# Rescheduling of the packed q/k rotary round trip, the accumulating weight loads of the a_v product and their G2 buffer, and the first index-score accumulation

A Trainium2 kernel in Tile, reviewed for correctness before it was run.

## The reference

~~~python
import jax, jax.numpy as jnp
from jax import lax
import numpy as np
D_MODEL = 1024
BATCH = 1
SEQ = 512
DEPTH = 1
CHUNK = 128
A_GROUPS = 8
A_WIDTH = 1024
A_GROUP_DIM = A_WIDTH // A_GROUPS
N_HEADS = 8
N_KV_HEADS = 2
HEAD_DIM = 128
IDX_HEADS = 8
IDX_DIM = 64
TOPK_MAX = 256
Q_BLOCK = 128
ROPE_THETA = 500000.0
ROT_DIM = HEAD_DIM // 4
IDX_ROT_DIM = IDX_DIM // 4
D_FF = -(-8 * D_MODEL // (3 * 256)) * 256
EPS = 1e-6
NEG_INF = -1e30
IN_SIZES = (A_WIDTH, A_WIDTH, N_HEADS * HEAD_DIM, N_KV_HEADS * HEAD_DIM,
            N_KV_HEADS * HEAD_DIM, IDX_HEADS * IDX_DIM, IDX_DIM, IDX_HEADS,
            D_MODEL, D_MODEL)
IN_COLS = sum(IN_SIZES)
kernel_name = "hybrid_gated_gmlp_dsa_block"
def rms_norm(x, g):
    xf = x.astype(jnp.float32)
    y = xf * lax.rsqrt(jnp.mean(xf * xf, axis=-1, keepdims=True) + EPS)
    return (y * g.astype(jnp.float32)).astype(x.dtype)
def layer_norm(x, g, b):
    xf = x.astype(jnp.float32)
    mu = jnp.mean(xf, axis=-1, keepdims=True)
    var = jnp.mean(jnp.square(xf - mu), axis=-1, keepdims=True)
    y = (xf - mu) * lax.rsqrt(var + EPS)
    return (y * g.astype(jnp.float32) + b.astype(jnp.float32)).astype(x.dtype)
def partial_rope(x, pos, rot_dim):
    inv_freq = ROPE_THETA ** (-jnp.arange(0, rot_dim, 2, dtype=jnp.float32) / rot_dim)
    ang = pos.astype(jnp.float32)[..., None] * inv_freq
    cos = jnp.cos(ang)[:, :, None, :]
    sin = jnp.sin(ang)[:, :, None, :]
    xr = x[..., :rot_dim].astype(jnp.float32)
    x1, x2 = xr[..., : rot_dim // 2], xr[..., rot_dim // 2:]
    rot = jnp.concatenate([x1 * cos - x2 * sin, x2 * cos + x1 * sin], axis=-1)
    return jnp.concatenate([rot.astype(x.dtype), x[..., rot_dim:]], axis=-1)
def chunked_gmlp(u, v, w_s, b_s, ln_g, ln_b):
    bsz, s, _ = u.shape
    n = s // CHUNK
    v = layer_norm(v, ln_g, ln_b).reshape(bsz, n, CHUNK, A_GROUPS, A_GROUP_DIM)
    mask = jnp.tril(jnp.ones((CHUNK, CHUNK), dtype=w_s.dtype))
    mixed = jnp.einsum('gts,bnsgc->bntgc', w_s * mask, v) + b_s.T[None, None, :, :, None]
    return u * mixed.reshape(bsz, s, A_WIDTH)
def dsa_attention(q, k, v, qi, ki, wi):
    bsz, s = q.shape[0], q.shape[1]
    top_k = min(TOPK_MAX, s // 4)
    n_blocks = s // Q_BLOCK
    key_pos = jnp.arange(s)
    ki32 = ki.astype(jnp.float32)
    gather = jax.vmap(lambda kk, ii: kk[ii])
    def block(i):
        start = i * Q_BLOCK
        qb = lax.dynamic_slice_in_dim(q, start, Q_BLOCK, axis=1)
        qib = lax.dynamic_slice_in_dim(qi, start, Q_BLOCK, axis=1).astype(jnp.float32)
        wib = lax.dynamic_slice_in_dim(wi, start, Q_BLOCK, axis=1).astype(jnp.float32)
        qpos = start + jnp.arange(Q_BLOCK)
        causal = key_pos[None, :] <= qpos[:, None]
        logits = jnp.einsum('bthd,bsd->bths', qib, ki32) * (IDX_DIM ** -0.5)
        score = jnp.einsum('bth,bths->bts', wib * (IDX_HEADS ** -0.5), jax.nn.relu(logits))
        score = jnp.where(causal[None], score, -jnp.inf)
        sel_score, sel_idx = lax.top_k(score, top_k)
        valid = jnp.isfinite(sel_score)
        k_sel = gather(k, sel_idx).astype(jnp.float32)
        v_sel = gather(v, sel_idx).astype(jnp.float32)
        qg = qb.reshape(bsz, Q_BLOCK, N_KV_HEADS, N_HEADS // N_KV_HEADS, HEAD_DIM)
        att = jnp.einsum('btgrd,btkgd->btgrk', qg.astype(jnp.float32), k_sel) * (HEAD_DIM ** -0.5)
        att = jnp.where(valid[:, :, None, None, :], att, NEG_INF)
        p = jax.nn.softmax(att, axis=-1)
        o = jnp.einsum('btgrk,btkgd->btgrd', p, v_sel).astype(q.dtype)
        return o.reshape(bsz, Q_BLOCK, N_HEADS * HEAD_DIM)
    out = lax.map(block, jnp.arange(n_blocks))
    return out.transpose(1, 0, 2, 3).reshape(bsz, s, N_HEADS * HEAD_DIM)
def hybrid_layer(x, c, positions, w_ada, b_ada, norm1_g, w_in, gmlp_ln_g, gmlp_ln_b,
                 gmlp_w_s, gmlp_b_s, idx_k_ln_g, idx_k_ln_b, w_proj_a, w_proj_b, w_out,
                 norm2_g, w_ffn_in, w_ffn_out):
    bsz, s, _ = x.shape
    mod = jax.nn.silu(c) @ w_ada + b_ada
    shift1, scale1, gate1, shift2, scale2, gate2 = [m[:, None, :] for m in jnp.split(mod, 6, axis=-1)]
    h = rms_norm(x, norm1_g) * (1.0 + scale1) + shift1
    z = h @ w_in
    split_points = []
    acc = 0
    for sz in IN_SIZES[:-1]:
        acc += sz
        split_points.append(acc)
    a_u, a_v, q, k, v, qi, ki, wi, g_a, g_b = jnp.split(z, split_points, axis=-1)
    y_a = chunked_gmlp(jax.nn.gelu(a_u), jax.nn.gelu(a_v), gmlp_w_s, gmlp_b_s, gmlp_ln_g, gmlp_ln_b)
    q = partial_rope(q.reshape(bsz, s, N_HEADS, HEAD_DIM), positions, ROT_DIM)
    k = partial_rope(k.reshape(bsz, s, N_KV_HEADS, HEAD_DIM), positions, ROT_DIM)
    v = v.reshape(bsz, s, N_KV_HEADS, HEAD_DIM)
    qi = partial_rope(qi.reshape(bsz, s, IDX_HEADS, IDX_DIM), positions, IDX_ROT_DIM)
    ki = layer_norm(ki, idx_k_ln_g, idx_k_ln_b)
    ki = partial_rope(ki[:, :, None, :], positions, IDX_ROT_DIM)[:, :, 0, :]
    y_b = dsa_attention(q, k, v, qi, ki, wi)
    merged = jax.nn.sigmoid(g_a) * (y_a @ w_proj_a) + jax.nn.sigmoid(g_b) * (y_b @ w_proj_b)
    x = x + gate1 * (merged @ w_out)
    h2 = rms_norm(x, norm2_g) * (1.0 + scale2) + shift2
    f_g, f_u = jnp.split(h2 @ w_ffn_in, 2, axis=-1)
    x = x + gate2 * ((jax.nn.silu(f_g) * f_u) @ w_ffn_out)
    return x
def setup_inputs(seed: int = 0) -> dict:
    key = jax.random.key(seed)
    ks = jax.random.split(key, 24)
    f32 = jnp.float32
    nrm = lambda k_, shape, scale: jax.random.normal(k_, shape, f32) * scale
    d = D_MODEL
    x = jax.random.normal(ks[0], (BATCH, SEQ, d), f32)
    c = jax.random.normal(ks[1], (BATCH, d), f32)
    offset = jax.random.randint(ks[2], (BATCH, 1), 0, 1024, dtype=jnp.int32)
    positions = offset + jnp.arange(SEQ, dtype=jnp.int32)[None, :]
    return {
        "x": x,
        "c": c,
        "positions": positions,
        "w_ada": nrm(ks[3], (DEPTH, d, 6 * d), 0.5 * d ** -0.5),
        "b_ada": nrm(ks[4], (DEPTH, 6 * d), 0.02),
        "norm1_g": 1.0 + nrm(ks[5], (DEPTH, d), 0.02),
        "w_in": nrm(ks[6], (DEPTH, d, IN_COLS), d ** -0.5),
        "gmlp_ln_g": 1.0 + nrm(ks[7], (DEPTH, A_WIDTH), 0.02),
        "gmlp_ln_b": nrm(ks[8], (DEPTH, A_WIDTH), 0.02),
        "gmlp_w_s": nrm(ks[9], (DEPTH, A_GROUPS, CHUNK, CHUNK), 0.5 * CHUNK ** -0.5),
        "gmlp_b_s": 1.0 + nrm(ks[10], (DEPTH, A_GROUPS, CHUNK), 0.02),
        "idx_k_ln_g": 1.0 + nrm(ks[11], (DEPTH, IDX_DIM), 0.02),
        "idx_k_ln_b": nrm(ks[12], (DEPTH, IDX_DIM), 0.02),
        "w_proj_a": nrm(ks[13], (DEPTH, A_WIDTH, d), A_WIDTH ** -0.5),
        "w_proj_b": nrm(ks[14], (DEPTH, N_HEADS * HEAD_DIM, d), (N_HEADS * HEAD_DIM) ** -0.5),
        "w_out": nrm(ks[15], (DEPTH, d, d), d ** -0.5),
        "norm2_g": 1.0 + nrm(ks[16], (DEPTH, d), 0.02),
        "w_ffn_in": nrm(ks[17], (DEPTH, d, 2 * D_FF), d ** -0.5),
        "w_ffn_out": nrm(ks[18], (DEPTH, D_FF, d), D_FF ** -0.5),
        "final_norm_g": 1.0 + nrm(ks[19], (d,), 0.02),
    }
def reference(x, c, positions, w_ada, b_ada, norm1_g, w_in, gmlp_ln_g, gmlp_ln_b,
              gmlp_w_s, gmlp_b_s, idx_k_ln_g, idx_k_ln_b, w_proj_a, w_proj_b, w_out,
              norm2_g, w_ffn_in, w_ffn_out, final_norm_g):
    for l in range(DEPTH):
        x = hybrid_layer(x, c, positions, w_ada[l], b_ada[l], norm1_g[l], w_in[l],
                         gmlp_ln_g[l], gmlp_ln_b[l], gmlp_w_s[l], gmlp_b_s[l],
                         idx_k_ln_g[l], idx_k_ln_b[l], w_proj_a[l], w_proj_b[l], w_out[l],
                         norm2_g[l], w_ffn_in[l], w_ffn_out[l])
    return rms_norm(x, final_norm_g)
_drawn_inputs = setup_inputs
def setup_inputs(seed=0):
    import zlib
    import numpy as np
    out = dict(_drawn_inputs(seed))
    spreads = {}
    factors = {'b_ada': 2.858,
     'norm1_g': 8.0,
     'gmlp_ln_g': 8.0,
     'gmlp_ln_b': 8.0,
     'gmlp_b_s': 8.0,
     'idx_k_ln_g': 8.0,
     'idx_k_ln_b': 8.0,
     'norm2_g': 8.0,
     'final_norm_g': 2.837}
    for name, (base, spread) in spreads.items():
        noise = np.random.default_rng([zlib.crc32(name.encode()), seed]).standard_normal(out[name].shape)
        drawn = base * np.exp(spread * noise) if base else spread * noise
        out[name] = __import__('jax').numpy.asarray(drawn.astype(out[name].dtype))
    for name, factor in factors.items():
        out[name] = (out[name] * factor).astype(out[name].dtype)
    return out
~~~

## The kernel before

This version passed the check below.

Parts that the change does not touch are left out, as marked.

~~~python
import math
from collections import deque
from contextlib import ExitStack
import concourse.bass as bass
import concourse.tile as tile
from concourse import mybir
from concourse._compat import with_exitstack
F32 = mybir.dt.float32
F32R = mybir.dt.float32r
I32 = mybir.dt.int32
AF = mybir.ActivationFunctionType
OP = mybir.AluOpType
AX = mybir.AxisListType
S = 512
D = 1024
DFF = 2816
EPS = 1e-6
MAGIC = 12582912.0
TWO_PI = (6.28125, 0.0019350051879882812, 3.019813448190689e-07, 1.0253131677018246e-11)
FILL = -3.0e38
TAKEN = -3.39e38
NEG = -1e30
KZ = ([0, 1, 2, 3, 4, 5, 6, 7, 12, 13, 20], [8, 9, 10, 11, 16, 17, 18, 19, 14, 15, 21])
NZ = 6
# ... lines 25 to 45 left out
def block_kernel(ctx: ExitStack, tc: tile.TileContext, x, x_t, w_in,
# ... lines 47 to 49 left out
    T, V, A, P, SY = nc.tensor, nc.vector, nc.scalar, nc.gpsimd, nc.sync
    ctx.enter_context(tc.manual_schedule())
    tiny = ctx.enter_context(tc.tile_pool(name="tiny", bufs=1))
    base = ctx.enter_context(tc.tile_pool(name="base", bufs=1))
    psum = ctx.enter_context(tc.tile_pool(name="psum", bufs=1, space=bass.MemoryType.PSUM))
# ... lines 55 to 66 left out
    HOME = {f"S2_{k}": 192 * (1 - k % 2) for k in range(8)} | {"E2": 0, "E3": 192, "E4": 0, "E7": 192, "E1": 0}
    def at_line(pool, tag, dims, dt, name, off=0):
        n = math.prod(dims)
        pad = 256 if tag == "E6" else (256 - HOME[tag]) % 256 or 192 if tag in HOME else 0
        t = pool.tile([128, n + pad // 4], dt, name=name, tag=tag, bufs=1)
# ... lines 72 to 75 left out
    def bank(k, name="bank"):
        return (two[0] if k > 5 else psum).tile([128, 512], F32, name=name, tag=f"b{k}", bufs=1)
    def f(ap):
        return ap.bitcast(F32)
    def rows_bcast(vec, n):
        return bass.AP(tensor=vec.tensor, offset=vec.offset, ap=[[0, 128], [1, n]])
    def mm3(o, wl, rl, start, stop, **kw):
        (wh, wlo), (rh, rlo) = wl, rl
        T.matmul(o, wh, rh, start=start, stop=False, **kw)
# ... lines 85 to 88 left out
    RAWB = 3
# ... lines 90 to 98 left out
    def issue(i):
# ... lines 100 to 106 left out
        elif e["kind"] == "m" and e["mid"]:
            raw = mid.tile([128, 1024], F32, name="mraw", tag=e["mid"], bufs=1)
        else:
            raw = base.tile([128, 1024], F32, name="raw", tag="raw", bufs=RAWB)
# ... lines 111 to 119 left out
    def prep(i):
# ... lines 121 to 125 left out
        if e["where"] is None:
            hi = base.tile([128, 1024], F32R, name="hi", tag="hi", bufs=3)
            lo = base.tile([128, 1024], F32R, name="lo", tag="lo", bufs=3)
# ... lines 129 to 138 left out
        chunk[i] = (e["view"](hi), e["view"](lo))
    def ensure(upto):
        upto = min(upto, len(stream) - 1, st["limit"] - 1)
        while True:
# ... lines 143 to 153 left out
    def room(i):
# ... lines 155 to 162 left out
        return sum(p["kind"] == "w" or not (p["early"] or p["mid"]) for p in pend) < RAWB
    def get(i, ahead=2):
        k = wseq.index(i)
        ensure(wseq[min(k + ahead, len(wseq) - 1)])
        return chunk[i]
    cols = tiny.tile([128, 80], F32, name="cols")
# ... lines 169 to 173 left out
    ident = tiny.tile([128, 128], F32, name="ident")
    mid_stack = ExitStack()
    mid = mid_stack.enter_context(tc.tile_pool(name="mid", bufs=1))
    csb = base.tile([128, D], F32, name="csb", tag="csb", bufs=1)
    crow = mid.tile([128, D], F32, name="crow", tag="A0", bufs=1)[0:1]
    pack = mid.tile([128, 195], F32, name="pack", tag="A2", bufs=1)
    SY.dma_start(pack, small)
    A.dma_start(crow, c_row)
    vmid = mid_stack.enter_context(tc.tile_pool(name="vmid", bufs=1))
# ... lines 183 to 185 left out
    base.tile([128, 16], F32, name="fill")
    def s2pair(k, dt=F32R, name="s2"):
        return at_line(base, f"S2_{k}", (2, S), dt, f"{name}{k}")
    G1 = tiny.tile([128, 2, 8], F32, name="G1")
    Gc = tiny.tile([128, 2, 16], F32, name="Gc")
    gcol = tiny.tile([128, 32], F32, name="gcol")
    gturn = tiny.tile([128, 32], F32, name="gturn")
    half_sum = tiny.tile([128, 48], F32, name="half_sum")
    dram = ctx.enter_context(tc.tile_pool(name="dram", bufs=1, space=bass.MemoryType.DRAM))
    grow = [dram.tile([1, D], F32, name=f"grow{g}") for g in range(2)]
# ... lines 196 to 245 left out
    W_Q = [group(w_in, 3584 + 256 * g) for g in range(2)]
    W_VKI = [add_w(w_in, kts, ((3328, 256), (4096, 72)), 328) for kts in ([0, 1, 2], [3, 4, 5], [6, 7])]
# ... lines 248 to 255 left out
    W_AU = [group(w_in, 256 * g, pool=2) for g in range(4)]
    W_GA, W_PA = [], []
# ... lines 258 to 260 left out
    W_GB = [group(w_in, 5192 + 256 * g, pool=2 * (g == 1), mods=mm_ if g else None, nm=(g > 1, 1), mraw=False)
# ... lines 262 to 266 left out
    W_PB = [group(w_pb, 256 * g, mods=mm_, nm=((0, 1), (1, 1), (1, 0), (0, 0))[g], mraw="k_hi") for g in range(4)]
    W_O = [add_w(w_o, [k0, k0 + 1], 512 * h, 512, V, where) for h, k0, where in
# ... lines 269 to 271 left out
    W_F = [group(w_ffn_in, c, where=wh) for c in (0, DFF)]
    st["limit"] = len(stream)
    wsum = {n: dram.tile([11 * 128, 512], F32, name=f"wsum{n}") for n in (1, 2, 3, 4)}
    W_Z = {}
# ... lines 276 to 326 left out
    xts = [mid.tile([128, 4, S], F32, name=f"xt{i}", tag=f"P{i}", bufs=1) for i in range(2)]
# ... lines 328 to 332 left out
    for i in range(4):
        t = base.tile([128, D], F32, name=f"x{i}", tag=f"X{i}", bufs=1)
# ... lines 335 to 338 left out
    sm = tiny.tile([128, 64], F32, name="sm")
    mhalf = tiny.tile([128, 8], F32, name="mhalf")
# ... lines 341 to 345 left out
    ones = mid.tile([128, 128], F32, name="ones", tag="A3", bufs=1)
# ... lines 347 to 352 left out
    def t512(name, dt=F32):
        return base.tile([128, 512], dt, name=name, tag="t512", bufs=3)
# ... lines 355 to 360 left out
    R = mid.tile([128, 6, 128], F32, name="ropes", tag="A1", bufs=1)
# ... lines 362 to 379 left out
    sn = mid.tile([128, 4, 128], F32, name="sn", tag="A2", bufs=1)
    tab = {"i": mid.tile([128, 2, S], F32, name="tab_i", tag="G2", bufs=1),
           "q": mid.tile([128, 2, S], F32, name="tab_q", tag="G3", bufs=1)}
# ... lines 383 to 412 left out
    base.tile([128, D], F32, name="home", tag="gate", bufs=1)
# ... lines 414 to 419 left out
    def sw(k, dt, name, off=0):
        n = 4 * S
        t = base.tile([128, n + 64 * (k == 1)], dt, name=name, tag=f"SW{k}", bufs=1)
# ... lines 423 to 426 left out
    def stage_E(kt):
# ... lines 428 to 430 left out
        else:
            V.tensor_scalar(hT[kt][0], v, g, sh, op0=OP.mult, op1=OP.add)
        hfs[kt] = x_kt(kt)
        A.activation(hfs[kt], v, AF.Identity, scale=g, bias=sh)
    pc = early.enter_context(tc.tile_pool(name="early", bufs=1, space=bass.MemoryType.PSUM)).tile(
# ... lines 436 to 438 left out
    rb = mid.tile([128, S], F32, name="rb", tag="A0", bufs=1)
    def keep_warm(n):
        for _ in range(n):
            T.matmul(warm[:, :128], ident, ident, start=True, stop=True)
    def turn(i):
        for kt in range(3):
            T.transpose(xp[kt][:, i * 128:(i + 1) * 128], xt[i][:, kt * 128:(kt + 1) * 128], ident)
# ... lines 446 to 453 left out
    def scale_x(i):
        V.tensor_scalar(xt[i][:, :384], xt[i][:, :384], ss1[:, i:i + 1], None, op0=OP.mult)
    for i in range(4):
        norm1(i)
# ... lines 458 to 465 left out
    def copy_x(c):
        for kt in (1, 2):
            A.activation(x_kt(kt)[:, c], xp[kt][:, c], AF.Copy)
    turn(0)
    turn(1)
    copy_x(slice(0, 256))
    A.activation(xt[3][:, :384], xt[3][:, :384], AF.Copy, scale=ss1[:, 3:4])
    ensure(W1M[1])
    for n in range(3):
        spread(n)
    turn(2)
    spread(3)
    turn(3)
    keep_warm(6)
    A.activation(rb, rbp, AF.Copy)
    copy_x(slice(256, 512))
    ensure(W1[0])
    stage_E(0)
    def low_w1(kt):
# ... lines 485 to 490 left out
    low_w1(0)
    pk = [bank(4, "k0"), bank(5, "k1")]
    pq = [bank(i, f"q{i}") for i in range(4)]
    outs = pk + pq
    FIRST = [min(2 * kt + 3, 15) for kt in range(8)]
    BEHIND = [min(2 * kt + 4, 15) for kt in range(8)]
    ensure(W1M[2])
    for kt in range(8):
        hi, lo = chunk[W1[kt]]
        V.tensor_sub(hT[kt][1], hfs[kt], f(hT[kt][0]))
        ensure(W1M[FIRST[kt]])
        if kt < 7:
            ensure(W1[kt + 1])
        wl = [(hi[:, 0, m * 128:(m + 1) * 128], lo[:, 0, m * 128:(m + 1) * 128]) for m in range(6)]
        hh, hl = hT[kt]
# ... lines 506 to 512 left out
        if kt < 7:
# ... lines 514 to 519 left out
            run_chain(kt == 1)
            ensure(W1M[BEHIND[kt]])
            stage_E(kt + 1)
        else:
            ensure(W_Q[0][1])
        if kt in (1, 2):
            A.activation(csb[:, (kt - 1) * 512:kt * 512], pc[:, (kt - 1) * 512:kt * 512], AF.Copy)
        if kt == 3:
            sines()
        if kt == 4:
            triu = mid.tile([128, 2, 128], F32, name="triu", tag="ql", bufs=2)[:, 0]
            SY.dma_start(triu, consts)
            for b in range(4):
                table_dma("q", b)
# ... lines 534 to 538 left out
    two.append(ctx.enter_context(tc.tile_pool(name="two", bufs=1, space=bass.MemoryType.PSUM)))
# ... lines 540 to 551 left out
        V.tensor_add(v, v, sh)
    class Packed:
        def __init__(self, tag, srcs):
            ne = 2 * len(srcs)
            self.srcs, self.ne = srcs, ne
            self.d = [dram.tile([128, S], F32, name=f"pk{len(packs)}{k}") for k in range(2)]
            t = at_line(base, tag, (2, S), F32, "pk")
            self.a, self.b = t[:, 0], t[:, 1]
        def load(self):
            ne, rows = self.ne, 16 * self.ne
            d = self.d[0][:2 * rows].rearrange("(h e p) n -> h p e n", h=2, p=16)
            for j, t in enumerate(self.srcs):
                for h in range(2):
                    P.dma_start(d[h, :, 2 * j:2 * j + 2], t[16 * h:16 * h + 16])
            for o, flip in ((self.a, 0), (self.b, 1)):
                for h in range(2):
                    for r in range(0, 64, rows):
                        P.dma_start(o[64 * h + r:64 * h + r + rows], self.d[0][rows * (h ^ flip):rows * (h ^ flip) + rows])
        def turn(self):
            V.tensor_mul(self.b, self.b, tab["q"][:, 1])
            V.tensor_mul(self.a, self.a, tab["q"][:, 0])
            V.tensor_add(self.a, self.a, self.b)
        def back(self):
            P.dma_start(self.d[1], self.a)
            d = self.d[1].rearrange("(h e p) n -> h p e n", h=2, p=16)
            for j, t in enumerate(self.srcs):
                for h in range(2):
                    P.dma_start(t[16 * h:16 * h + 16], d[h, :, 2 * j:2 * j + 2])
    kf = mid.tile([128, 2, S], F32, name="kf", tag="A0", bufs=1)
    mid.tile([128, 16], F32, name="pad")
    qif = [mid.tile([128, 2, S], F32, name=f"qif{i}", tag=f"G{i}", bufs=1) for i in range(2)]
    qi_h = [s2pair(k, F32R, "qih") for k in (0, 1)]
    qi_l = [s2pair(k, F32R, "qil") for k in (2, 3)]
    qf = [base.tile([128, 2, S], F32, name=f"qf{g}", tag=f"X{g}", bufs=1) for g in range(4)]
    pv = []
    for m in range(4):
        A.activation(qf[m // 2][:, m % 2], pq[m], AF.Copy)
    for e in range(2):
        A.activation(kf[:, e], pk[e], AF.Copy)
    packs = {}
    def pack_load(n, *srcs):
        packs[n] = Packed("S2_4", srcs)
        packs[n].load()
    pack_load("q0", *qf[:2])
    def qi_a(m):
        rope_a(("qi", m), qif[m // 2][:, m % 2, 128:], "i", 128, 128)
    def qi_b(m, first):
# ... lines 599 to 607 left out
    SH = {}
    def h_block(key):
        kh, th = {"A11": (0, 0), "A21": (0, 1), "A12": (1, 0), "A22": (1, 1),
                  "S1": (0, 1), "S2": (0, 0), "S3": (1, 1), "S4": (1, 0)}[key]
        return xts[kh][:, :, th * 256:(th + 1) * 256]
    def h_sum(key):
        a, b = {"S1": ("A21", "A22"), "S2": ("A11", "S1"), "S3": ("S2", "A22"), "S4": ("A12", "S2")}[key]
        V.tensor_sub(h_block(key), h_block(a), h_block(b))
    def h_split(key):
        if key == "S1":
            t = [at_line(base, f"S2_{k}", (4, 256), F32R, "sh", 192) for k in (6, 7)]
        else:
            t = [(base if g == "gate" else vmid if g == "L" else mid).tile([128, 4, 256], F32R, name="sh", tag=g, bufs=1)
# ... lines 621 to 623 left out
    for n in (0, 1):
        mid.tile([128, 4, 256], F32, name="home", tag=("k_hi", "k_lo")[n], bufs=1)
    kk = []
    def k_tiles():
        kk.extend(mid.tile([128, 2, S], F32R, name=t, tag=t, bufs=1) for t in ("k_hi", "k_lo"))
    k_pl = mid.tile([128, 2, 128], F32, name="k_pl")
    def k_b(h):
        if not kk:
            k_tiles()
        split(kk[0][:, h], kk[1][:, h], kf[:, h])
        A.activation(k_pl[:, h], kf[:, h, :128], AF.Copy)
    v_hi, v_lo = (vmid.tile([128, 4, 256], F32R, name=t, tag=t, bufs=1) for t in ("v_hi", "v_lo"))
    kit = mid.tile([128, 4, 64], F32, name="kit", tag="A1", bufs=1)
    kinb = mid.tile([128, 1024], F32, name="kin", tag="A2", bufs=1)
    kin = kinb[:, :512].rearrange("p (a n) -> p a n", a=4)
    wi = mid.tile([128, 4, 8], F32, name="wi")
    bst = kinb[:, 512:608].rearrange("p (a n) -> p a n", a=4)
    vmid.tile([128, 1024], F32, name="home", tag="L", bufs=1)
    mid.tile([128, 32], F32, name="fill")
    mv = tiny.tile([128, 4, 2], F32, name="mv")
    rki = sm[:, 8:12]
    def ki_stats():
# ... lines 646 to 651 left out
        for tk in range(4):
            A.activation(wi[:, tk], pv[tk][:, 320:328], AF.Copy, scale=8 ** -0.5)
            A.activation(v_hi[:, tk], pv[tk][:, :256], AF.Copy)
    def ki_norm():
        for tk in range(4):
            V.tensor_scalar(kin[:, tk].rearrange("p (a n) -> p a n", a=2),
                            kit[:, tk, None, :].to_broadcast([128, 2, 64]), mv[:, tk, 0:1], rki[:, tk:tk + 1],
                            op0=OP.subtract, op1=OP.mult)
        for tk in range(4):
            V.tensor_sub(v_lo[:, tk], pv[tk][:, :256], f(v_hi[:, tk]))
    ki_t = mid.tile([128, 2, S], F32R, name="ki_t", tag="A3", bufs=1)
# ... lines 663 to 669 left out
    def ki_a():
        p = kp[0]
        kr.append(mid.tile([128, S], F32, name="kr", tag="A1", bufs=1))
# ... lines 673 to 677 left out
    sco = [mid.tile([128, (i + 1) * 128], F32, name=f"sco{i}", tag=f"sco{i}", bufs=1) for i in range(4)]
# ... lines 679 to 692 left out
    def idx_acc(u):
        i, h = u
        n = (i + 1) * 128
        rl = t512("rl")
        A.activation(rl[:, :n], ip[u][:, :n], AF.Relu, scale=0.125)
        if h == 0:
            P.memset(sco[i], 0.0)
        V.scalar_tensor_tensor(sco[i], rl[:, :n], wi[:, i, h:h + 1], sco[i], op0=OP.mult, op1=OP.add)
        if h == 7:
            causal(i, FILL)
    def causal(i, fill):
        d = sco[i][:, i * 128:(i + 1) * 128]
        P.affine_select(d, d, pattern=[[-1, 128]], compare_op=OP.is_ge, fill=fill, base=0, channel_multiplier=1)
    m8s = {}
    def topk_max():
        for i in (3, 2, 1):
            m8s[i] = tiny.tile([128, 8], F32, name="m8", tag=f"m8_{i}", bufs=1)
            V.max(m8s[i], sco[i])
    def topk_replace():
        for i in (3, 2, 1):
            V.match_replace(out=sco[i], in_to_replace=m8s[i], in_values=sco[i], imm_value=TAKEN)
    def topk_end(i):
        V.tensor_scalar(sco[i], sco[i], -3.2e38, NEG, op0=OP.is_gt, op1=OP.mult)
    P.memset(sco[0], 0.0)
    causal(0, NEG)
    bg = deque()
    def run_bg(us):
        while bg and us > 0:
            cost, fn = bg.popleft()
            fn()
            us -= cost
    def opt_b(ids, K, rhs, banks, evac, per_chunk=None, post=None, midway=None, step=None, ahead=2, t0=0):
        pb = [bank(b, "pb") for b in banks]
        for i in ids:
            if per_chunk:
                per_chunk()
            hi, lo = get(i, ahead)
            kts = stream[i]["kts"]
            for j, kt in enumerate(kts):
                for m in range(2):
                    cc = slice(m * 128, (m + 1) * 128)
                    mm3(pb[m][:, t0:], (hi[:, j, cc], lo[:, j, cc]), tuple(t[:, t0:] for t in rhs[kt]), kt == 0,
                        kt == K - 1)
                if midway and j == 1:
                    midway()
            if step:
# ... lines 739 to 746 left out
    def opt_a_mm(o, tk, hi, lo, kts, lhs, K, first=True):
        for j, kt in enumerate(kts):
            a = tuple(t[:, tk * 128:(tk + 1) * 128] for t in lhs[kt])
            mm3(o, a, (hi[:, j], lo[:, j]), kt == 0 and first, kt == K - 1, skip_group_check=True)
    GB_ = [0]
    def nbanks():
# ... lines 753 to 759 left out
    def idx_mms(n):
        while iu[0] < 24 and n:
            idx_mm(units[iu[0]])
            iu[0] += 1
            n -= 1
    def rope_pack(n):
        packs[n].turn()
        packs[n].back()
    qstep = [0, 0]
    QT = {0: [lambda: h_sum("S1"), lambda: h_split("S1")],
          1: [lambda: h_sum("S2"), lambda: h_sum("S3")],
          2: [lambda: qi_a(0)],
          3: [lambda: qi_b(0, 1), lambda: qi_a(1), lambda: qi_b(0, 0)],
          4: [lambda: qi_b(1, 1), lambda: qi_a(2), lambda: qi_b(1, 0)],
          5: [lambda: qi_b(2, 1), lambda: qi_a(3), lambda: qi_b(2, 0), lambda: h_split("S3")],
          6: [lambda: qi_b(3, 1), lambda: qi_b(3, 0), lambda: h_sum("S4")],
          7: [ki_stats, ki_norm],
          8: [lambda: h_split("S2")],
          9: [lambda: av_issue(0, "B11", "T1", "B22", "B21", "T3"), lambda: h_split("S4")],
          10: [lambda: av_w(0, "B11")]}
    def q_tasks():
        s = qstep[0]
        qstep[0] += 1
        for fn in QT.get(s, []):
            fn()
        idx_accs()
# ... lines 786 to 789 left out
    def vki():
        pv.extend(bank(b, f"pv{i}") for i, b in enumerate((4, 5, 2, 3)))
        for ci, i in enumerate(W_VKI):
            q_tasks()
            hi, lo = get(i)
            kts = stream[i]["kts"]
            for tk in range(4):
                for j, kt in enumerate(kts):
                    a = tuple(t[:, tk * 128:(tk + 1) * 128] for t in hT[kt])
                    mm3(pv[tk][:, :328], a, (hi[:, j], lo[:, j]), kt == 0, kt == 7)
# ... lines 800 to 804 left out
    def q_evac(g):
        def ev(pb):
            for m in range(2):
                if g < 2:
                    A.activation(qif[g][:, m, 128:], pb[m][:, 128:], AF.Copy)
                else:
                    A.activation(qf[g][:, m], pb[m], AF.Copy)
        return ev
    avr, avw = {}, {}
    AVB = {"B11": (0, 0), "B12": (0, 1), "B21": (1, 0), "B22": (1, 1)}
    def av_issue(g, *keys):
        for key in keys:
            if key == "T1":
                t = at_line(base, "S2_5", (4, 256), F32, "avr")
            elif key == "B21":
                t = mid.tile([128, 4, 256], F32, name="avr", tag="A1", bufs=1)
            else:
                t = base.tile([128, 4, 256], F32, name="raw", tag="raw", bufs=RAWB)
            avr[g, key] = t
            for n, b in enumerate({"T1": ("B11", "B12"), "T3": ("B12", "B22")}.get(key, (key,))):
                kh, ch = AVB[b]
                src = w_in(4 * kh, 4, ((1024 + 512 * g + 256 * ch, 256),)).rearrange("p (j n) -> p j n", j=4)
                if n:
                    P.dma_start(t, src, accum_op=OP.add)
                else:
                    SY.dma_start(t, src)
    def av_sum(g, key):
        avr[g, key] = t = avr[g, {"T2": "T1", "T4": "T2"}[key]]
        V.tensor_add(t, t, avr[g, {"T2": "B22", "T4": "B21"}[key]])
    def av_w(g, key):
        hi, lo = (base.tile([128, 4, 256], F32R, name=n, tag=n, bufs=3) for n in ("hi", "lo"))
        split(hi, lo, avr[g, key])
        avw[g, key] = (hi, lo)
    st_limit, st["limit"] = st["limit"], W_AU[0][0]
    for g in range(4):
        if g == 2:
# ... lines 841 to 843 left out
    vg = [mid.tile([128, 2, D], F32, name=f"vg{i}", tag=f"P{i}", bufs=1) for i in range(2)]
    late = {}
    def load_ln():
        for n, v, t in (("lng", gmlp_ln_g, "G0"), ("lnb", gmlp_ln_b, "G1")):
            late[n] = mid.tile([128, D], F32, name=n, tag=t, bufs=1)
            P.dma_start(late[n], rows_bcast(v, D))
    def load_ws():
        late["wmT"] = mid.tile([128, 8, 128], F32, name="wmT", tag="G2", bufs=1)
        P.dma_start(late["wmT"], gmlp_w_s)
    def load_bs():
        late["bsb"] = mid.tile([128, 8, 128], F32, name="bsb", tag="G3", bufs=1)
        P.dma_start(late["bsb"], bass.AP(tensor=gmlp_b_s.tensor, offset=gmlp_b_s.offset,
                                         ap=[[0, 128], [128, 8], [1, 128]]))
    def ws_mask():
        V.tensor_tensor(late["wmT"], late["wmT"], triu[:, None, :].to_broadcast([128, 8, 128]), op=OP.mult)
    for _ in range(16):
        bg.append((1.4, topk_max))
# ... lines 861 to 863 left out
    mva = tiny.tile([128, 4, 2], F32, name="mva")
    rva = sm[:, 12:16]
    def ln_v(tk, h):
        V.bn_stats(bst[:, tk, h * 6:h * 6 + 6], vg[tk // 2][:, tk % 2, h * 512:(h + 1) * 512])
        if h:
            V.bn_aggr(mva[:, tk], bst[:, tk, 0:12])
    AVP = [(0, "A11", "B11", True), (3, "S1", "T1", True), (1, "S2", "T2", False), (0, "A12", "B21", False),
           (2, "S3", "T3", False), (1, "S4", "B22", False), (2, "A22", "T4", False)]
    AV, kept = {}, {}
    def av_lhs(key):
        if key in SH:
            return SH[key]
        kh, th = {"A11": (0, 0), "A12": (1, 0), "A22": (1, 1)}[key]
        return tuple(t[:, :, th * 256:(th + 1) * 256] for t in (hw[kh], hw[2 + kh]))
    def av_copy(dst, src):
        AV[dst] = bank(dst, "pav")
        A.activation(AV[dst], AV[src], AF.Copy, scale=-1.0)
    def av_keep(k):
        kept[k] = base.tile([128, 512], F32, name="ps", tag="acc", bufs=2)
        A.activation(kept[k], AV[k], AF.Copy)
    def av_out(g, k):
        th, ch = k // 2, k % 2
        c = slice(g * 512 + ch * 256, g * 512 + ch * 256 + 256)
        A.activation(vg[th][:, :, c], AV[k].rearrange("p (e n) -> p e n", e=2), AF.Gelu_apprx_tanh)
    def av_add(k, op, src):
        op(AV[k], AV[k], kept[src])
    VT = {0: [lambda: av_w(0, "T1")],
          1: [lambda: av_sum(0, "T2"), lambda: av_w(0, "T2"), lambda: av_issue(1, "B11")],
          2: [lambda: av_w(0, "B21"), lambda: av_sum(0, "T4")],
          3: [lambda: av_w(0, "T3")],
          4: [lambda: av_w(0, "B22"), lambda: av_issue(1, "B22"), lambda: rope_pack("q0")],
          5: [lambda: av_w(0, "T4"), lambda: av_issue(1, "T1", "B21", "T3"), lambda: pack_load("k", kf)],
          6: [lambda: av_w(1, "B11")],
          7: [lambda: av_w(1, "T1"), load_ws],
          8: [lambda: av_w(1, "T2"), lambda: issue(W_AU[0][0])],
          9: [lambda: av_w(1, "B21"), lambda: av_sum(1, "T4"), lambda: rope_pack("k"), lambda: pack_load("q4", *qf[2:])],
          10: [lambda: av_w(1, "T3"), load_ln],
          11: [lambda: av_w(1, "B22"), lambda: issue(W_AU[0][1]), lambda: ln_v(0, 0)],
          12: [lambda: av_w(1, "T4"), lambda: ln_v(1, 0), lambda: rope_pack("q4"), load_bs],
          13: [lambda: ensure(W_AU[0][0]), lambda: ln_v(2, 0), lambda: ln_v(3, 0), ws_mask]}
    VT[8].insert(0, lambda: av_sum(1, "T2"))
    def av_post(g, p):
        if p == 0:
            av_copy(1, 0)
        elif p == 1:
            av_keep(3)
        elif p == 2:
            av_copy(2, 1)
        elif p == 3:
            av_out(g, 0)
            av_add(1, V.tensor_add, 3)
        elif p == 4:
            av_keep(2)
        elif p == 5:
            av_out(g, 1)
            av_add(3, V.tensor_sub, 2)
# ... lines 920 to 922 left out
    for s in range(15):
        for fn in VT.get(s, []):
            fn()
        if s:
            av_post(*divmod(s - 1, 7))
        if iu[1] < 24:
            idx_accs()
        elif s < 13:
            run_bg(1.0)
        if s == 14:
# ... lines 933 to 937 left out
        for e in range(2):
            o = slice(e * 128, (e + 1) * 128)
            for j in range(4):
                mm3(AV[k][:, e * 256:(e + 1) * 256], (ah[:, j, o], al[:, j, o]), (wh[:, j], wl[:, j]),
                    start and e + j == 0, j == 3, skip_group_check=True)
        idx_mms(2)
    gate_b[1] = base.tile([128, D], F32, name="gate1b", tag="gate", bufs=1)
    def ln_v2(tk):
        v = vg[tk // 2][:, tk % 2]
        V.scalar_tensor_tensor(v, v, mva[:, tk, 0:1], late["lng"], op0=OP.subtract, op1=OP.mult)
        V.scalar_tensor_tensor(v, v, rva[:, tk:tk + 1], late["lnb"], op0=OP.mult, op1=OP.add)
    S2P = [s2pair(k, F32R, "y") for k in range(8)]
    yT = [(S2P[m // 2][:, m % 2], S2P[4 + m // 2][:, m % 2]) for m in range(8)]
# ... lines 951 to 958 left out
    def mix_ev(m):
        u, p = ub[m], mp[m]
        y = t512("y")
        V.tensor_tensor(y.rearrange("p (a n) -> p a n", a=4), p.rearrange("p (a n) -> p a n", a=4),
                        late["bsb"][:, m, None, :].to_broadcast([128, 4, 128]), op=OP.add)
        V.tensor_mul(y, y, u)
        split(yT[m][0], yT[m][1], y)
    ub = {}
    austep = [0, 0]
    AT = {3: [0], 4: [1, 2], 5: [3], 6: [4], 7: [5], 8: [6], 9: [7]}
    def au_post():
        for m in AT.get(austep[1], []):
            mix_mm(m)
        austep[1] += 1
    def au_tasks():
        s = austep[0]
        austep[0] += 1
        if s < 2:
            k_b(s)
        if s == 0:
            for tk in range(4):
                ln_v(tk, 1)
            rstd(rva, mva[:, :, 1], 4, 1.0)
            run_bg(0.8)
        elif s == 1:
            ln_v2(0)
            ln_v2(1)
        elif s == 2:
            ln_v2(2)
            ln_v2(3)
        for m in AT.get(s - 1, []):
            mix_ev(m)
        if s > 2:
# ... lines 992 to 994 left out
    def au_evac(g):
        def ev(pb):
            u = mid.tile([128, 2, S], F32, name="u", tag="A1" if g % 2 else "A0", bufs=1)
# ... lines 998 to 1001 left out
    for g in range(4):
        opt_b(W_AU[g], 8, hT, nbanks(), au_evac(g), au_tasks, au_post)
    aun = [(i, hp) for i in (3, 2, 1, 0) for hp in range(4)]
    AS = {}
    SCALE = 128 ** -0.5
    def at_split(u, apart=False):
# ... lines 1008 to 1010 left out
        qh = mid.tile([128, 2, 128], F32R, name="qh", tag="qh", bufs=2)
        ql = mid.tile([128, 2, 128], F32R, name="ql", tag="ql", bufs=2)
        AS["q", u] = (qh, ql)
        src = qf[hp][:, :, i * 128:(i + 1) * 128]
        A.activation(qh, src, AF.Copy)
        if apart:
            return lambda: V.tensor_sub(ql, src, f(qh))
        V.tensor_sub(ql, src, f(qh))
    part = [mid.tile([128, 4, S], F32, name=f"part{i}", tag=f"P{i}", bufs=1) for i in range(2)]
    sig = {}
    def ga_evac(g):
        def ev(pb):
            sg = sig[g] = mid.tile([128, 2, S], F32, name="sg", tag="A3", bufs=1)
# ... lines 1024 to 1027 left out
    def pa_evac(g):
        def ev(pb):
            def mul():
                for m in range(2):
                    k = 2 * g + m
                    V.tensor_mul(part[k // 4][:, k % 4], pb[m], sig[g][:, m])
            if g < 3:
                mul()
# ... lines 1036 to 1038 left out
    NU = len(aun)
    gbp, gbt, gbn = {}, {}, [0]
    S2B, yb = [], []
    NT = 4
    pd = [dram.tile([32, 4096], F32, name=f"pd{k}") for k in range(NT)]
    def at_qk(u):
# ... lines 1045 to 1047 left out
        for e in range(2):
            p = bank((4 if u < NT and u % 2 else 2) + e, "qk")
            AS["s", u, e] = p
            if i == 0:
                T.matmul(p[:, :nn], qf[hp][:, e, :nn], k_pl[:, g], start=True, stop=True)
                continue
            qh, ql = AS["q", u]
            mm3(p[:, :nn], (qh[:, e], ql[:, e]), (kk[0][:, g, :nn], kk[1][:, g, :nn]), True, True)
    def at_soft_a(u):
# ... lines 1057 to 1061 left out
        else:
            t = mid.tile([128, 2, S], F32, name="pt", tag=f"A{k}", bufs=1)
            pt = [t[:, 0], t[:, 1]]
            AS["w", u] = t
        mx = tiny.tile([128, 8], F32, name="mx", tag="mx", bufs=3)
        for e in range(2):
            V.tensor_tensor_reduce(out=pt[e][:, :n], in0=AS["s", u, e][:, :n], in1=sco[i], scale=1.0,
                                   scalar=-3.4e38, op0=OP.add, op1=OP.max, accum_out=mx[:, e:e + 1])
        V.tensor_scalar(mx[:, 2:4], mx[:, 0:2], -SCALE, None, op0=OP.mult)
        AS["p", u] = (pt, mx)
    def at_exp(u):
# ... lines 1073 to 1082 left out
    def at_soft_b(u):
# ... lines 1084 to 1088 left out
        for e in range(1 if u < NT else 2):
            V.tensor_scalar(pt[e][:, :n], pt[e][:, :n], mx[:, 6 + e:7 + e], None, op0=OP.mult)
    def at_turn(u):
        t = AS["t", u] = mid.tile([128, 4, 4, 2, 32], F32, name="tn", tag=f"G{2 + u % 2}", bufs=1)
        V.transpose(t.rearrange("p c k e j -> p e k c j"),
                    AS["w", u].rearrange("p e (k c j) -> p e k c j", c=4, j=32))
    def at_out(u):
        t = AS["t", u].rearrange("p c k e j -> p (c k) (e j)")
        to = pd[u].rearrange("a (m r x) -> r a m x", r=4, x=64)
        for r in range(4):
            SY.dma_start(to[r], t[32 * r:32 * r + 32])
    def at_in(u):
        t = AS["l", u] = (mid if u % 2 else vmid).tile([128, 1024], F32, name="ld", tag="G1" if u % 2 else "L", bufs=1)
        rows = pd[u].rearrange("a (c m) -> c a m", c=4)
        for c in range(4):
            P.dma_start(t[32 * c:32 * c + 32], rows[c])
    def th_tl(*tags):
        return [mid.tile([128, 4, 256], F32R, name=n, tag=t, bufs=1) for n, t in zip(("th", "tl"), tags)]
    def at_halves(u):
        th, tl = AS["t", u] = th_tl(*(("G2", "G3") if u else ("A2", "A3")))
        for k in (0, 2):
            o, ol = (x[:, k:k + 2].rearrange("p s n -> p (s n)") for x in (th, tl))
# ... lines 1111 to 1151 left out
    def gb_part(n, ahead=2):
        for k in range(gbn[0], min(gbn[0] + n, 32)):
# ... lines 1154 to 1163 left out
            if kt == 7:
                gbt[g] = mid.tile([128, 2, S], F32, name=f"gb{g}", tag=f"G{g}", bufs=1)
# ... lines 1166 to 1168 left out
    GBN = [0, 0, 3, 3, 3, 2, 2, 2, 1, 2, 2, 2, 2, 2, 2, 2, 1, 1, 0]
# ... lines 1170 to 1222 left out
    for i in range(4):
        xt[i] = base.tile([128, D], F32, name=f"xr{i}", tag=f"X{i}", bufs=1)
# ... lines 1225 to 1227 left out
    OM = {"A11": 0, "S1": 1, "S2": 2, "A12": 3, "S3": 0, "S4": 1, "A22": 2}
    OW = {"B11": ("k_lo", "A3"), "T1": ("v_hi", "v_lo"), "T2": ("G0", "G1"), "T4": ("k_lo", "A3")}
    def o_issue(*which):
        for name, kh, h, tag in (("B11", 0, 0, "A1"), ("B12", 0, 1, "A0"), ("B22", 1, 1, "A2"), ("B21", 1, 0, "k_hi")):
            if name not in which:
                continue
            t = oraw[name] = mid.tile([128, 2, S], F32, name="oraw", tag=tag, bufs=1)
            SY.dma_start(t.rearrange("p j n -> p (j n)"), w_o(2 * kh, 2, ((h * 512, 512),)))
    def o_w(key, src):
        if key in OW:
            ow[key] = tuple((vmid if t[0] == "v" else mid).tile([128, 2, S], F32R, name="ow", tag=t, bufs=1)
                            for t in OW[key])
        else:
            ow[key] = tuple(base.tile([128, 2, S], F32R, name=t, tag=t, bufs=3) for t in ("hi", "lo"))
# ... lines 1242 to 1278 left out
    O_STEPS = [[lambda: o_w("B11", "B11")],
# ... lines 1280 to 1296 left out
    ss2 = tiny.tile([128, 4, 5], F32, name="ss2")
# ... lines 1298 to 1313 left out
    HB = {}
# ... lines 1315 to 1324 left out
    def norm2_T(half):
        if half:
            h2w = sw(0, F32, "h2f")
        for kh in range(2):
            HB[kh, half] = [at_line(base, f"S2_{(kh * 2 + half) * 2 + e}", (4, 256), F32R, "h2", 192) for e in range(2)]
            if half == 0:
                t = ffn[0].tile([128, 4, 256], F32, name="h2f", tag=f"F{kh}", bufs=1)
# ... lines 1332 to 1351 left out
    NQ = 18
    sraw, sd, saw = {}, {}, []
    def s_issue(q):
# ... lines 1355 to 1359 left out
        for kh in range(2):
            if both is not None:
                t = both[:, kh]
            elif q % 2 and kh:
                t = ffn[0].tile([128, 4, 2, 128], F32, name="raw", tag="F0" if q > 0 else "E5", bufs=1)
            else:
                t = base.tile([128, 4, 2, 128], F32, name="raw", tag="raw", bufs=RAWB)
            SY.dma_start(t.rearrange("p j a n -> p (j a n)"), w_ffn_in(4 * kh, 4, ((c0, 256),)))
            sraw[q].append(t)
    def s_pair(q, n):
        if q % 2 == 0:
            return (base.tile([128, 4, 2, 128], F32R, name="hi", tag="hi", bufs=3),
                    base.tile([128, 4, 2, 128], F32R, name="lo", tag="lo", bufs=3))
# ... lines 1373 to 1376 left out
    def s_prep(q):
# ... lines 1378 to 1382 left out
        def a0():
            if q == -1:
                saw.append(sw(1, F32R, "sa", 32))
            d["A"] = tuple(base.tile([128, 4, 128], F32R, name="sa", tag="acc", bufs=2) if q == -2 else
# ... lines 1387 to 1415 left out
    def keep(Z, src, tag):
        Z["s", src] = [t512("ps") if tag is None else base.tile([128, 512], F32, name="ps", tag=tag, bufs=2)
# ... lines 1418 to 1423 left out
    O, OB = {}, ((4, 5), (6, 7), (0, 1), (2, 3))
# ... lines 1425 to 1459 left out
    ffn.append(ctx.enter_context(tc.tile_pool(name="ffn", bufs=1)))
# ... lines 1461 to 1517 left out
    gate_b[2] = base.tile([128, D], F32, name="gate2b", tag="gate", bufs=1)
    gz = {}
    gq = {}
    def gtile(m):
        if m not in gq:
            n = 4 if m < 20 else 2
            t = (sw((2, 3, 0)[m // 4], F32, "gq") if m < 12 else
                 ffn[0].tile([128, n, S], F32, name="gq", tag=("E5", "E6", "F1")[(m - 12) // 4], bufs=1))
# ... lines 1526 to 1541 left out
    EV = (f_evac, fu_evac)
    TB = {}
# ... lines 1544 to 1555 left out
    def last_load(k):
        if not mgr:
            t = ffn[0].tile([128, 2, 1024], F32, name="mraw", tag="E6", bufs=1)
# ... lines 1559 to 1563 left out
    ZA = {"A11": ("S2_0", "E2", "F0"), "S1": ("E4", "S2_4", "S2_6"), "S2": ("E3", "E7", "S2_7"),
          "A12": ("E0", "E1", "S2_2"), "S3": ("S2_0", "E2", "F0"), "A22": ("E4", "S2_4", "S2_6"),
          "S4": ("E3", "E7", "S2_7")}
    AT_ = {"A11": (0, 0), "A21": (0, 1), "A12": (1, 0), "A22": (1, 1), "S1": (0, 1), "S4": (0, 1), "S2": (0, 0),
# ... lines 1568 to 1640 left out
    for q in range(-2, NQ):
# ... lines 1642 to 1647 left out
        R = [bank(k, "R")[:, :256] for k in ((4, 1, 0, 7), (5, 2, 3, 6))[q % 2]]
        ps = [ffn[0].tile([128, 256], F32, name="ps", tag="rt", bufs=2) for _ in range(2)]
# ... lines 1650 to 1658 left out
        cur = dict(fs)
        def out_direct(m, p, u=u, dst=dict(enumerate([dst[0], dst[1]])), cur=cur):
            if u:
                V.tensor_mul(dst[m][:, t0], cur[m][:, t0], p)
            else:
                A.activation(dst[m][:, t0], p, AF.Silu)
        def out_late(m, u=u, dst=dict(enumerate([dst[0], dst[1]])), cur=cur):
            if u:
                V.tensor_mul(dst[m][:, t1], dst[m][:, t1], cur[m][:, t1])
# ... lines 1668 to 1736 left out
    Z, ZB = {}, ((4, 7), (0, 1), (2, 3), (5, 6))
# ... lines 1738 to 1744 left out
    ALL = slice(0, 512)
# ... lines 1746 to 1764 left out
    def z_out(src, between=lambda: None):
        Z["s", src] = [t512("ps") if src == 3 else base.tile([128, 512], F32, name="ps", tag="acc", bufs=2)
# ... lines 1767 to 1784 left out
    def load_fng():
        fng.append(ffn[0].tile([128, D], F32, name="fng", tag="E0", bufs=1))
# ... lines 1787 to 1854 left out
_INS = ["x", "x_t", "w_in", "gmlp_ln_g", "gmlp_ln_b", "gmlp_w_s", "gmlp_b_s",
        "w_proj_a", "w_proj_b", "w_out", "w_ffn_in", "w_ffn_out", "final_norm_g", "small", "consts",
        "c_row", "w_shsc"]
_OUTS = [((1, 512, 1024), "float32")]
# ... lines 1859 to 1866 left out
def kernel(**inputs):
# ... lines 1868 to 1891 left out
    for name in _INS:
        a = _np.ascontiguousarray(given[name])
        arrays[f"in_{name}_dram"] = a
        args.append(nc.dram_tensor(f"in_{name}_dram", a.shape, _mybir.dt.from_np(a.dtype), kind="ExternalInput").ap())
    for i, (shape, dtype) in enumerate(_OUTS):
        dt = _mybir.dt.from_np(_np.dtype(dtype))
        args.append(nc.dram_tensor(f"out_{i}_dram", shape, dt, kind="ExternalOutput").ap())
# ... lines 1899 to 1904 left out
~~~

## The change

The change breaks the rotary round trip through DRAM into five separately placed steps (gather, fetch, turn, put, scatter), so each DMA has one or more product steps to finish before the next engine needs its result. It likewise separates the accumulating half of the T1 and T3 weight loads from the plain load, and starts the second group's T1 early in the slot of the spent index table. The mixing-weight load and its mask move later, after that slot is free again. The first index head now writes the score directly, replacing a GpSimd memset followed by an accumulate.

~~~diff
--- before.py
+++ after.py
@@ -551,30 +551,33 @@
         v, sh = rp[key]
         V.tensor_add(v, v, sh)
     class Packed:
         def __init__(self, tag, srcs):
-            ne = 2 * len(srcs)
-            self.srcs, self.ne = srcs, ne
-            self.d = [dram.tile([128, S], F32, name=f"pk{len(packs)}{k}") for k in range(2)]
-            t = at_line(base, tag, (2, S), F32, "pk")
-            self.a, self.b = t[:, 0], t[:, 1]
-        def load(self):
-            ne, rows = self.ne, 16 * self.ne
-            d = self.d[0][:2 * rows].rearrange("(h e p) n -> h p e n", h=2, p=16)
+            self.srcs, self.rows = srcs, 32 * len(srcs)
+            self.d = [dram.tile([128, S], F32, name=f"pk{tag}{k}") for k in range(2)]
+        def part(self, k, n):
+            return self.d[k][:n].rearrange("(h e p) n -> h p e n", h=2, p=16)
+        def gather(self):
+            d = self.part(0, 2 * self.rows)
             for j, t in enumerate(self.srcs):
                 for h in range(2):
                     P.dma_start(d[h, :, 2 * j:2 * j + 2], t[16 * h:16 * h + 16])
+        def fetch(self):
+            t = at_line(base, "S2_4", (2, S), F32, "pk")
+            self.a, self.b = t[:, 0], t[:, 1]
             for o, flip in ((self.a, 0), (self.b, 1)):
                 for h in range(2):
-                    for r in range(0, 64, rows):
-                        P.dma_start(o[64 * h + r:64 * h + r + rows], self.d[0][rows * (h ^ flip):rows * (h ^ flip) + rows])
+                    for r in range(0, 64, self.rows):
+                        P.dma_start(o[64 * h + r:64 * h + r + self.rows],
+                                    self.d[0][self.rows * (h ^ flip):self.rows * (h ^ flip) + self.rows])
         def turn(self):
             V.tensor_mul(self.b, self.b, tab["q"][:, 1])
             V.tensor_mul(self.a, self.a, tab["q"][:, 0])
             V.tensor_add(self.a, self.a, self.b)
-        def back(self):
+        def put(self):
             P.dma_start(self.d[1], self.a)
-            d = self.d[1].rearrange("(h e p) n -> h p e n", h=2, p=16)
+        def scatter(self):
+            d = self.part(1, 128)
             for j, t in enumerate(self.srcs):
                 for h in range(2):
                     P.dma_start(t[16 * h:16 * h + 16], d[h, :, 2 * j:2 * j + 2])
     kf = mid.tile([128, 2, S], F32, name="kf", tag="A0", bufs=1)
@@ -587,13 +590,10 @@
     for m in range(4):
         A.activation(qf[m // 2][:, m % 2], pq[m], AF.Copy)
     for e in range(2):
         A.activation(kf[:, e], pk[e], AF.Copy)
-    packs = {}
-    def pack_load(n, *srcs):
-        packs[n] = Packed("S2_4", srcs)
-        packs[n].load()
-    pack_load("q0", *qf[:2])
+    packs = {n: Packed(n, v) for n, v in (("q0", qf[:2]), ("k", [kf]))}
+    packs["q0"].gather()
     def qi_a(m):
         rope_a(("qi", m), qif[m // 2][:, m % 2, 128:], "i", 128, 128)
     def qi_b(m, first):
         v = qif[m // 2][:, m % 2, 128:]
@@ -695,10 +695,11 @@
         n = (i + 1) * 128
         rl = t512("rl")
         A.activation(rl[:, :n], ip[u][:, :n], AF.Relu, scale=0.125)
         if h == 0:
-            P.memset(sco[i], 0.0)
-        V.scalar_tensor_tensor(sco[i], rl[:, :n], wi[:, i, h:h + 1], sco[i], op0=OP.mult, op1=OP.add)
+            V.tensor_scalar(sco[i], rl[:, :n], wi[:, i, 0:1], None, op0=OP.mult)
+        else:
+            V.scalar_tensor_tensor(sco[i], rl[:, :n], wi[:, i, h:h + 1], sco[i], op0=OP.mult, op1=OP.add)
         if h == 7:
             causal(i, FILL)
     def causal(i, fill):
         d = sco[i][:, i * 128:(i + 1) * 128]
@@ -761,23 +762,20 @@
         while iu[0] < 24 and n:
             idx_mm(units[iu[0]])
             iu[0] += 1
             n -= 1
-    def rope_pack(n):
-        packs[n].turn()
-        packs[n].back()
     qstep = [0, 0]
     QT = {0: [lambda: h_sum("S1"), lambda: h_split("S1")],
           1: [lambda: h_sum("S2"), lambda: h_sum("S3")],
-          2: [lambda: qi_a(0)],
+          2: [lambda: qi_a(0), packs["q0"].fetch],
           3: [lambda: qi_b(0, 1), lambda: qi_a(1), lambda: qi_b(0, 0)],
           4: [lambda: qi_b(1, 1), lambda: qi_a(2), lambda: qi_b(1, 0)],
           5: [lambda: qi_b(2, 1), lambda: qi_a(3), lambda: qi_b(2, 0), lambda: h_split("S3")],
           6: [lambda: qi_b(3, 1), lambda: qi_b(3, 0), lambda: h_sum("S4")],
           7: [ki_stats, ki_norm],
           8: [lambda: h_split("S2")],
           9: [lambda: av_issue(0, "B11", "T1", "B22", "B21", "T3"), lambda: h_split("S4")],
-          10: [lambda: av_w(0, "B11")]}
+          10: [lambda: av_w(0, "B11"), lambda: av_acc(0, "T1")]}
     def q_tasks():
         s = qstep[0]
         qstep[0] += 1
         for fn in QT.get(s, []):
@@ -813,22 +811,23 @@
     avr, avw = {}, {}
     AVB = {"B11": (0, 0), "B12": (0, 1), "B21": (1, 0), "B22": (1, 1)}
     def av_issue(g, *keys):
         for key in keys:
-            if key == "T1":
+            if key == "T1" and g:
+                t = mid.tile([128, 4, 256], F32, name="avr", tag="G2", bufs=1)
+            elif key == "T1":
                 t = at_line(base, "S2_5", (4, 256), F32, "avr")
             elif key == "B21":
                 t = mid.tile([128, 4, 256], F32, name="avr", tag="A1", bufs=1)
             else:
                 t = base.tile([128, 4, 256], F32, name="raw", tag="raw", bufs=RAWB)
             avr[g, key] = t
-            for n, b in enumerate({"T1": ("B11", "B12"), "T3": ("B12", "B22")}.get(key, (key,))):
-                kh, ch = AVB[b]
-                src = w_in(4 * kh, 4, ((1024 + 512 * g + 256 * ch, 256),)).rearrange("p (j n) -> p j n", j=4)
-                if n:
-                    P.dma_start(t, src, accum_op=OP.add)
-                else:
-                    SY.dma_start(t, src)
+            SY.dma_start(t, av_src(g, {"T1": "B11", "T3": "B12"}.get(key, key)))
+    def av_src(g, b):
+        kh, ch = AVB[b]
+        return w_in(4 * kh, 4, ((1024 + 512 * g + 256 * ch, 256),)).rearrange("p (j n) -> p j n", j=4)
+    def av_acc(g, key):
+        P.dma_start(avr[g, key], av_src(g, {"T1": "B12", "T3": "B22"}[key]), accum_op=OP.add)
     def av_sum(g, key):
         avr[g, key] = t = avr[g, {"T2": "T1", "T4": "T2"}[key]]
         V.tensor_add(t, t, avr[g, {"T2": "B22", "T4": "B21"}[key]])
     def av_w(g, key):
@@ -886,23 +885,23 @@
         c = slice(g * 512 + ch * 256, g * 512 + ch * 256 + 256)
         A.activation(vg[th][:, :, c], AV[k].rearrange("p (e n) -> p e n", e=2), AF.Gelu_apprx_tanh)
     def av_add(k, op, src):
         op(AV[k], AV[k], kept[src])
-    VT = {0: [lambda: av_w(0, "T1")],
-          1: [lambda: av_sum(0, "T2"), lambda: av_w(0, "T2"), lambda: av_issue(1, "B11")],
-          2: [lambda: av_w(0, "B21"), lambda: av_sum(0, "T4")],
-          3: [lambda: av_w(0, "T3")],
-          4: [lambda: av_w(0, "B22"), lambda: av_issue(1, "B22"), lambda: rope_pack("q0")],
-          5: [lambda: av_w(0, "T4"), lambda: av_issue(1, "T1", "B21", "T3"), lambda: pack_load("k", kf)],
-          6: [lambda: av_w(1, "B11")],
-          7: [lambda: av_w(1, "T1"), load_ws],
-          8: [lambda: av_w(1, "T2"), lambda: issue(W_AU[0][0])],
-          9: [lambda: av_w(1, "B21"), lambda: av_sum(1, "T4"), lambda: rope_pack("k"), lambda: pack_load("q4", *qf[2:])],
-          10: [lambda: av_w(1, "T3"), load_ln],
-          11: [lambda: av_w(1, "B22"), lambda: issue(W_AU[0][1]), lambda: ln_v(0, 0)],
-          12: [lambda: av_w(1, "T4"), lambda: ln_v(1, 0), lambda: rope_pack("q4"), load_bs],
-          13: [lambda: ensure(W_AU[0][0]), lambda: ln_v(2, 0), lambda: ln_v(3, 0), ws_mask]}
-    VT[8].insert(0, lambda: av_sum(1, "T2"))
+    pq0, pkk, pq4 = packs["q0"], packs["k"], Packed("q4", qf[2:])
+    VT = {0: [lambda: av_w(0, "T1"), lambda: av_acc(0, "T3"), lambda: av_issue(1, "T1"), pq0.turn],
+          1: [lambda: av_sum(0, "T2"), lambda: av_w(0, "T2"), lambda: av_issue(1, "B11"), pq0.put, pkk.gather],
+          2: [lambda: av_w(0, "B21"), lambda: av_sum(0, "T4"), lambda: av_acc(1, "T1")],
+          3: [lambda: av_w(0, "T3"), pq0.scatter, pkk.fetch],
+          4: [lambda: av_w(0, "B22"), lambda: av_issue(1, "B22")],
+          5: [lambda: av_w(0, "T4"), lambda: av_issue(1, "B21", "T3"), pkk.turn],
+          6: [lambda: av_w(1, "B11"), pkk.put, pq4.gather],
+          7: [lambda: av_w(1, "T1"), lambda: av_acc(1, "T3")],
+          8: [lambda: av_sum(1, "T2"), lambda: av_w(1, "T2"), lambda: issue(W_AU[0][0]), pkk.scatter, pq4.fetch],
+          9: [lambda: av_w(1, "B21"), lambda: av_sum(1, "T4")],
+          10: [lambda: av_w(1, "T3"), pq4.turn],
+          11: [lambda: av_w(1, "B22"), lambda: issue(W_AU[0][1]), lambda: ln_v(0, 0), load_ln, pq4.put],
+          12: [lambda: av_w(1, "T4"), lambda: ln_v(1, 0), load_bs],
+          13: [lambda: ensure(W_AU[0][0]), lambda: ln_v(2, 0), lambda: ln_v(3, 0), load_ws, pq4.scatter]}
     def av_post(g, p):
         if p == 0:
             av_copy(1, 0)
         elif p == 1:
@@ -974,8 +973,10 @@
         s = austep[0]
         austep[0] += 1
         if s < 2:
             k_b(s)
+        if s == 1:
+            ws_mask()
         if s == 0:
             for tk in range(4):
                 ln_v(tk, 1)
             rstd(rva, mva[:, :, 1], 4, 1.0)
~~~

## The check

The check is the build for the chip, then a run in the instruction-level simulator with its race detector on. The run must end, and the outputs must be finite and agree with the reference within bounds. The ways it can end:

A. it passes
B. a data race: two accesses to the same memory (SBUF, PSUM or DRAM) that nothing orders, a PSUM bank conflict among them
C. a semaphore race: a wait that different increments can meet, or an increment or clear that is not ordered with a wait and can change what the wait sees
D. deadlock or hang: instructions wait on each other for ever, whether the build finds the cycle, the simulator stops, or the run times out
E. NaN or inf turns up in an output or on the way
F. wrong values: finite, but they differ from the reference by more than the check allows
G. a read of memory that was never written or still holds another tile's data, or an access out of bounds
H. the build refuses the kernel: no space, an operand or instruction that the hardware rules do not allow, or a check of the builder such as low-precision accumulation
I. the chip stops the program with an error

## The review, before the run

Order of risk: slot reuse in program order under `manual_schedule`, then data order of the split steps, then shapes and names.

**Slot G2 (least trusted).** It now holds `tab["i"]`, then the second group's T1 from step 0, then `wmT`.
- T1 is loaded at step 0, accumulated at 2 and split at 7. It becomes T2 in place at 8 and T4 at 9, and has its last read in `av_w(1, "T4")` at 12. `load_ws` sits at 13, after that read.
- The other end is the last read of `tab["i"]`. The query ropes end at q step 6.
- The ki rope is partly hidden. It works in `kr` on tag A1, and `av_issue(0, ... "B21" ...)` takes A1 at q step 9. For scoring to start in the q phase, where `q_tasks` already calls `idx_accs()`, `kr` must be finished before that. So the table is spent before step 0.
- No S operand can be in G2. S1 to S4 are read at steps 8, 9, 11 and 12, yet the earlier version already gave G2 to `wmT` at step 7.

**Slot S2_4.** q0 is fetched at q step 2 and last read by `put` at step 1. k is fetched at 3 and put at 6. q4 is fetched at 8 and put at 11. The y tiles come later. Each new tile follows the old tile's last access in program order, so no slot cycle arises. The old code held this slot from before q step 0, so nothing else can claim it in between. The q0 pack's `tile()` call is later, but the sizes are unchanged.

**Slot G3.** `pq4.turn` at step 10 is the last use of `tab["q"]`; `load_bs` follows at 12.

**raw, three slots.** The order is B11, B22, T3, B11', B22', T3', then two W_AU chunks. The reuse at step 4 follows `av_w(0, "B22")`. The one at 5 follows `av_w(0, "T3")` at 3. Those at 8 and 11 follow `av_w(1, "B11")` and `av_w(1, "B22")`. The order is as before.

**Accumulating loads.** All four `av_acc` calls are present, each after its plain load and before its split:
- T1 of group 0: q9, q10, step 0.
- T3 of group 0: q9, 0, 3.
- T1 of group 1: 0, 2, 7.
- T3 of group 1: 5, 7, 10.

The blocks match the old pairs, B11+B12 and B12+B22. Tile orders the second write after the first, as it did when they were adjacent.

**DRAM round trip.** `rows` is 64 for q and 32 for k, equal to the old `16 * ne`. `part(0, 64)` for k gives e=2, and both h halves are written before `fetch`. `put` fills all 128 rows before `scatter` reads `part(1, 128)`. The tile names pkq00 to pkq41 are distinct.

**qf and kf.** The late q heads are evacuated before step 0, and `pq4.gather` is at 6. The k scatter at 8 precedes `k_b`, which reads `kf` in the first two au steps. The q scatter at 13 precedes `at_split`. A0 is retaken by `u` only after both `k_b` calls.

**Mask.** `ws_mask` runs at au step 1, and the first `mix_mm` is at au post step 3. `triu` shares tag `ql` with `at_split`, which is defined and called only after the au loop.

**idx_acc.** For h == 0, `V.tensor_scalar(sco[i], rl[:, :n], wi[:, i, 0:1], None, op0=OP.mult)` writes all n = (i+1)*128 columns. That equals zero plus the product, and the old memset sat at the same head. Nothing is left unwritten.

**Python.** The lambdas naming `av_acc` run after its definition, and `packs` exists before `QT`. There are 8 + 3 = 11 q steps, so step 10 does run.

**GpSimd queue.** Its waits point only to earlier instructions, so no cycle forms.

Chances: A 0.86, B 0.03, C 0.01, D 0.04, E 0.01, F 0.02, G 0.01, H 0.02, I 0.00.

Forecast: A

## The result

The version passed the check. It also gave the right result on a Trainium2 chip.

## Which parts matter

Each of these was run through the same check:

- the change without its part at lines 699 to 767 (from `P.memset(sco[i], 0.0)`) of the kernel before: passed the check

## Why

The riskiest move is the second group's T1 into tag G2, between `tab["i"]` and `wmT`.
- In product-step order the T1 tile is loaded at 0 and accumulated at 2. It is split at 7, turned into T2 at 8 and into T4 at 9, and last read by `av_w(1, "T4")` at 12.
- `load_ws` stands at 13, so `wmT` claims the slot only after code that has already been issued. `ws_mask` follows in au step 1, ahead of the first `mix_mm` in au post step 3.

A small slip here is to leave `load_ws` at step 7, where it used to be (not run).
- In code order its GpSimd load would come first, then `pq4.fetch` at 8 on the same GpSimd queue, then `pq4.turn` at 10 on VectorE, then `av_w(1, "T4")` at 12, which still holds G2.
- The load would wait for the T4 split. That split (`split` itself is in lines left out; it is taken to subtract on VectorE, as `at_split` does) stands behind `pq4.turn`, which waits for `pq4.fetch`, and the fetch stands behind the load. That is a cycle.

S2_4 is shared by three packs in turn.
- q0 is fetched at q step 2, turned at product step 0 and put at 1. k is fetched at 3, turned at 5 and put at 6. q4 is fetched at 8, turned at 10 and put at 11.
- Each `fetch` comes after the previous `put`, and `put` is the last access to the tile, because `scatter` reads only `self.d[1]`.
- Had `pkk.fetch` been placed before `pq0.put`, both on GpSimd, the fetch would have waited for a release queued behind itself (not run).

The accumulating loads no longer follow their plain loads at once, but each still stands between its load and its first reader. For group 0, T1 goes q9, q10, step 0 and T3 goes q9, step 0, step 3. For group 1, T1 goes 0, 2, 7 and T3 goes 5, 7, 10. The second write is ordered after the first through the tile's access history. The Trainium skill, "DMA: Bandwidth & Descriptors", says an accumulate reads its destination and writes it later with nothing holding the bytes, so this wait is what keeps the sum right. Moving `av_acc(1, "T3")` past step 10 would have split only B12 and given finite wrong values (not run).

The DRAM halves keep their layout.
- `rows` is `32 * len(srcs)`, which equals the old `16 * ne`.
- `gather` fills `2 * rows` rows, and `fetch` reads those rows.
- `put` writes all 128 rows before `scatter` reads `part(1, 128)`. For k the inner loop still fills each 64-partition half with two copies of its 32 rows.
- The names now come from the pack's tag. This is needed because the q0 and k packs are built inside one dict expression, before `packs` itself exists.

The consumers come later. `pkk.scatter` at 8 precedes `k_b` in au steps 0 and 1, and `pq4.scatter` at 13 precedes every `at_split`. `tab["q"]` is last used at 10, and `load_bs` takes G3 at 12.

In `idx_acc`, head 0 writes all of `sco[i]` directly, since the tile has (i+1)*128 columns. The run without the part at lines 699 to 767, which holds this edit, also passed. So the pass does not depend on that edit, and the rest of the change stands without it.

No run separates the G2, S2_4 and accumulate moves from one another. The last read of `tab["i"]` by the ki rope lies in lines left out, and only the passing run closes it.

## On a chip

The version also gave the right result on a Trainium2 chip, so nothing is open on values for that run; whether the spread-out DMAs save time is shown by nothing here. The order of each accumulating load after its plain load rests on a semaphore wait that Tile must emit, which the Trainium skill's "DMA: Bandwidth & Descriptors" gives as the ordering a kernel author has.

## The review in hindsight

The forecast was right. The deciding step was following each reused slot through the numbered steps: "T1 is loaded at step 0, accumulated at 2 and split at 7", with `load_ws` at 13 after the last read at 12. The same was done for S2_4, where each `fetch` was set against the previous `put`.

One argument was weaker than it sounded. "For scoring to start in the q phase, where `q_tasks` already calls `idx_accs()`, `kr` must be finished before that" takes a call as proof that scoring had begun. The call may find nothing to do, so the printed lines do not fix when the ki rope last read `tab["i"]`.

"That equals zero plus the product" also skips the sign of zero. A negative weight times a zero relu gives -0.0, where the old sum gave +0.0. Both forms passed, so this decided nothing.

## What to carry to other kernels

When a load is split into separately placed issue, accumulate and use steps, write down the step number of each and check the order for every tile. When a buffer moves into another tag, find the old tile's last reader and the next tile's first writer, and check that the next writer comes after this tile's last read in code order. For loads queued on one engine, check also that none waits for a release that depends on something behind it in that queue.
